# Extra tensor-engine matmuls around the transposes of the attention pipeline, to keep the array clock up

A Trainium2 kernel in raw Bass, reviewed for correctness before it was run.

## The reference

~~~python
import jax, jax.numpy as jnp
from jax import lax
import numpy as np
D_MODEL = 1024
BATCH = 1
SEQ = 512
DEPTH = 2
N_A = DEPTH // 2
N_B = DEPTH - N_A
D_FF = 2816
NORM_EPS = 1e-6
RW_HEAD_DIM = 64
RW_HEADS = D_MODEL // RW_HEAD_DIM
LORA_DECAY = 64
LORA_ICLR = 64
LORA_GATE = 160
RW_GN_EPS = 64e-5
NSA_HEADS = 16
NSA_GROUPS = 4
HEADS_PER_GROUP = NSA_HEADS // NSA_GROUPS
HEAD_DIM = D_MODEL // NSA_HEADS
L_CMP = 32
D_CMP = 16
L_SEL = 64
N_SEL = 16
WINDOW = 512
CMP_HIDDEN = 256
Q_BLK = 32
ROPE_THETA = 10000.0
FORCE_SCORE = 1e6
NEG_INF = -1e30
kernel_name = 'rwkv7_nsa_yoco_macaron'
def rmsnorm(x, g):
    x32 = x.astype(jnp.float32)
    y = x32 * lax.rsqrt(jnp.mean(x32 * x32, axis=-1, keepdims=True) + NORM_EPS)
    return y.astype(x.dtype) * g
def swiglu(x, w_gate, w_up, w_down):
    return (jax.nn.silu(x @ w_gate) * (x @ w_up)) @ w_down
def rope(x, pos):
    half = x.shape[-1] // 2
    inv = ROPE_THETA ** (-jnp.arange(half, dtype=jnp.float32) / half)
    ang = pos.astype(jnp.float32)[:, None] * inv[None, :]
    cos = jnp.cos(ang)[None, :, None, :].astype(x.dtype)
    sin = jnp.sin(ang)[None, :, None, :].astype(x.dtype)
    x1, x2 = x[..., :half], x[..., half:]
    return jnp.concatenate([x1 * cos - x2 * sin, x2 * cos + x1 * sin], axis=-1)
def masked_softmax(logits, mask):
    p = jax.nn.softmax(jnp.where(mask, logits.astype(jnp.float32), NEG_INF), axis=-1)
    return jnp.where(mask, p, 0.0)
def rwkv7_time_mix(x, mu, w_rkv, w0, w_lora_a, w_lora_b, a0, a_lora_a, a_lora_b,
                   g_lora_a, g_lora_b, k_k, k_a, r_k, gn_w, gn_b, w_o):
    B, S, D = x.shape
    H, N = RW_HEADS, RW_HEAD_DIM
    xx = jnp.pad(x, ((0, 0), (1, 0), (0, 0)))[:, :-1] - x
    x_r, x_w, x_k, x_v, x_a, x_g = [x + xx * mu[i] for i in range(6)]
    rkv = jnp.einsum('cbsd,cde->cbse', jnp.stack([x_r, x_k, x_v]), w_rkv)
    r, k, v = rkv[0], rkv[1], rkv[2]
    w = -jax.nn.softplus(-(w0 + jnp.tanh(x_w @ w_lora_a) @ w_lora_b)) - 0.5
    decay = jnp.exp(-jnp.exp(w.astype(jnp.float32)))
    a = jax.nn.sigmoid(a0 + (x_a @ a_lora_a) @ a_lora_b)
    g = jax.nn.sigmoid(x_g @ g_lora_a) @ g_lora_b
    kk = (k * k_k).reshape(B, S, H, N).astype(jnp.float32)
    kk = kk / jnp.maximum(jnp.sqrt(jnp.sum(kk * kk, axis=-1, keepdims=True)), 1e-12)
    k = k * (1.0 + (a - 1.0) * k_a)
    heads = lambda t: t.reshape(B, S, H, N)
    r, k, v, a, decay = heads(r), heads(k), heads(v), heads(a), heads(decay)
    def step(state, inp):
        r_t, w_t, k_t, v_t, kk_t, a_t = inp
        sa = jnp.einsum('bhij,bhj->bhi', state, -kk_t)
        state = (state * w_t[:, :, None, :]
                 + sa[..., None] * (kk_t * a_t)[:, :, None, :]
                 + v_t[..., :, None] * k_t[..., None, :])
        return state, jnp.einsum('bhij,bhj->bhi', state, r_t)
    seq_first = lambda t: jnp.moveaxis(t.astype(jnp.float32), 1, 0)
    state0 = jnp.zeros((B, H, N, N), jnp.float32)
    _, y = lax.scan(step, state0, (seq_first(r), seq_first(decay), seq_first(k),
                                    seq_first(v), seq_first(kk), seq_first(a)))
    y = jnp.moveaxis(y, 0, 1)
    mean = jnp.mean(y, axis=-1, keepdims=True)
    var = jnp.mean((y - mean) ** 2, axis=-1, keepdims=True)
    y = ((y - mean) * lax.rsqrt(var + RW_GN_EPS)).reshape(B, S, D).astype(x.dtype) * gn_w + gn_b
    bonus = jnp.sum(r * k * r_k, axis=-1, keepdims=True) * v
    y = y + bonus.reshape(B, S, D)
    return (y * g) @ w_o
def nsa_shared_kv(x, kv_norm, kv_w, kv_k_norm, cmp_pos_k, cmp_k_w1, cmp_k_w2,
                  cmp_pos_v, cmp_v_w1, cmp_v_w2):
    B, S, _ = x.shape
    G, dh = NSA_GROUPS, HEAD_DIM
    h = rmsnorm(x, kv_norm)
    kv = (h @ kv_w).reshape(B, S, 6, G, dh)
    k_cmp_tok, v_cmp_tok, k_sel, v_sel, k_win, v_win = [kv[:, :, i] for i in range(6)]
    pos = jnp.arange(S)
    k_sel = rope(rmsnorm(k_sel, kv_k_norm[1]), pos)
    k_win = rope(rmsnorm(k_win, kv_k_norm[2]), pos)
    n_cmp = (S - L_CMP) // D_CMP + 1
    idx = jnp.arange(n_cmp)[:, None] * D_CMP + jnp.arange(L_CMP)[None, :]
    def compress(tok, pos_emb, w1, w2):
        blocks = tok[:, idx] + pos_emb[:, None, :]
        blocks = jnp.moveaxis(blocks, 3, 2).reshape(B, n_cmp, G, L_CMP * dh)
        return jax.nn.gelu(blocks @ w1) @ w2
    k_cmp = rmsnorm(compress(k_cmp_tok, cmp_pos_k, cmp_k_w1, cmp_k_w2), kv_k_norm[0])
    v_cmp = compress(v_cmp_tok, cmp_pos_v, cmp_v_w1, cmp_v_w2)
    return k_cmp, v_cmp, k_sel, v_sel, k_win, v_win
def nsa_attention(h, shared, w_q, q_norm, w_o):
    k_cmp, v_cmp, k_sel, v_sel, k_win, v_win = shared
    B, S, _ = h.shape
    H, G, HPG, dh = NSA_HEADS, NSA_GROUPS, HEADS_PER_GROUP, HEAD_DIM
    qg = h @ w_q
    q = rmsnorm(qg[..., :H * dh].reshape(B, S, H, dh), q_norm)
    q_rot = rope(q, jnp.arange(S))
    gates = jax.nn.sigmoid(qg[..., H * dh:].reshape(B, S, H, 3))
    n_blk = S // Q_BLK
    nsel = S // L_SEL
    n_top = min(N_SEL, nsel)
    n_cmp = k_cmp.shape[1]
    scale = dh ** -0.5
    lpad = L_CMP // D_CMP - 1
    stride = L_SEL // D_CMP
    span = stride + lpad
    lim = stride * (nsel - 1) + 1
    rpad = stride * (nsel - 1) + span - lpad - n_cmp
    kb_sel = jnp.transpose(k_sel.reshape(B, nsel, L_SEL, G, dh), (0, 3, 1, 2, 4))
    vb_sel = jnp.transpose(v_sel.reshape(B, nsel, L_SEL, G, dh), (0, 3, 1, 2, 4))
    k_win_pad = jnp.pad(k_win, ((0, 0), (WINDOW, 0), (0, 0), (0, 0)))
    v_win_pad = jnp.pad(v_win, ((0, 0), (WINDOW, 0), (0, 0), (0, 0)))
    cmp_end = jnp.arange(n_cmp) * D_CMP + L_CMP - 1
    blk = jnp.arange(nsel)
    bi = jnp.arange(B)[:, None, None, None]
    gi = jnp.arange(G)[None, None, :, None]
    def to_blocks(t):
        return jnp.moveaxis(t.reshape(B, n_blk, Q_BLK, G, HPG, t.shape[-1]), 1, 0)
    def attend(args):
        qc, qrc, gc, ci = args
        s0 = ci * Q_BLK
        t = s0 + jnp.arange(Q_BLK)
        lc = jnp.einsum('bqghd,bngd->bqghn', qc, k_cmp) * scale
        p_cmp = masked_softmax(lc, (cmp_end[None, :] <= t[:, None])[None, :, None, None, :])
        o_cmp = jnp.einsum('bqghn,bngd->bqghd', p_cmp.astype(v_cmp.dtype), v_cmp)
        imp = jnp.pad(jnp.sum(p_cmp, axis=3), ((0, 0), (0, 0), (0, 0), (lpad, rpad)))
        p_slc = imp[..., 0:lim:stride]
        for o in range(1, span):
            p_slc = p_slc + imp[..., o:o + lim:stride]
        cur = t // L_SEL
        forced = (blk[None, :] == 0) | (blk[None, :] == cur[:, None]) | (blk[None, :] == cur[:, None] - 1)
        future = blk[None, :] * L_SEL > t[:, None]
        score = jnp.where(forced[None, :, None, :], FORCE_SCORE, p_slc)
        score = jnp.where(future[None, :, None, :], -1.0, score)
        _, sel = lax.top_k(score, n_top)
        kg = kb_sel[bi, gi, sel].reshape(B, Q_BLK, G, n_top * L_SEL, dh)
        vg = vb_sel[bi, gi, sel].reshape(B, Q_BLK, G, n_top * L_SEL, dh)
        tok = (sel[..., None] * L_SEL + jnp.arange(L_SEL)).reshape(B, Q_BLK, G, n_top * L_SEL)
        ls = jnp.einsum('bqghd,bqgkd->bqghk', qrc, kg) * scale
        p_sel = masked_softmax(ls, (tok <= t[None, :, None, None])[:, :, :, None, :])
        o_sel = jnp.einsum('bqghk,bqgkd->bqghd', p_sel.astype(vg.dtype), vg)
        kw = lax.dynamic_slice_in_dim(k_win_pad, s0, WINDOW + Q_BLK, axis=1)
        vw = lax.dynamic_slice_in_dim(v_win_pad, s0, WINDOW + Q_BLK, axis=1)
        kpos = s0 - WINDOW + jnp.arange(WINDOW + Q_BLK)
        mw = (kpos[None, :] <= t[:, None]) & (kpos[None, :] > t[:, None] - WINDOW) & (kpos[None, :] >= 0)
        lw = jnp.einsum('bqghd,bkgd->bqghk', qrc, kw) * scale
        p_win = masked_softmax(lw, mw[None, :, None, None, :])
        o_win = jnp.einsum('bqghk,bkgd->bqghd', p_win.astype(vw.dtype), vw)
        return gc[..., 0:1] * o_cmp + gc[..., 1:2] * o_sel + gc[..., 2:3] * o_win
    o = lax.map(attend, (to_blocks(q), to_blocks(q_rot), to_blocks(gates), jnp.arange(n_blk)))
    o = jnp.moveaxis(o, 0, 1).reshape(B, S, H * dh)
    return o @ w_o
def setup_inputs(seed: int = 0) -> dict:
    key = jax.random.key(seed)
    ks = iter(jax.random.split(key, 64))
    nrm = lambda shape, s: jax.random.normal(next(ks), shape, jnp.float32) * s
    uni = lambda shape, lo, hi: jax.random.uniform(next(ks), shape, jnp.float32, lo, hi)
    D, H, dh, G = D_MODEL, NSA_HEADS, HEAD_DIM, NSA_GROUPS
    return {
        'x': nrm((BATCH, SEQ, D), 1.0),
        'norm_ffn1': 1.0 + nrm((DEPTH, D), 0.02),
        'ffn1_w_gate': nrm((DEPTH, D, D_FF), D ** -0.5),
        'ffn1_w_up': nrm((DEPTH, D, D_FF), D ** -0.5),
        'ffn1_w_down': nrm((DEPTH, D_FF, D), D_FF ** -0.5),
        'norm_mix': 1.0 + nrm((DEPTH, D), 0.02),
        'norm_ffn2': 1.0 + nrm((DEPTH, D), 0.02),
        'ffn2_w_gate': nrm((DEPTH, D, D_FF), D ** -0.5),
        'ffn2_w_up': nrm((DEPTH, D, D_FF), D ** -0.5),
        'ffn2_w_down': nrm((DEPTH, D_FF, D), D_FF ** -0.5),
        'rw_mu': uni((N_A, 6, D), 0.0, 1.0),
        'rw_w_rkv': nrm((N_A, 3, D, D), D ** -0.5),
        'rw_w0': uni((N_A, D), -5.0, 1.0),
        'rw_w_lora_a': nrm((N_A, D, LORA_DECAY), D ** -0.5),
        'rw_w_lora_b': nrm((N_A, LORA_DECAY, D), 0.1 * LORA_DECAY ** -0.5),
        'rw_a0': nrm((N_A, D), 0.1),
        'rw_a_lora_a': nrm((N_A, D, LORA_ICLR), D ** -0.5),
        'rw_a_lora_b': nrm((N_A, LORA_ICLR, D), 0.5 * LORA_ICLR ** -0.5),
        'rw_g_lora_a': nrm((N_A, D, LORA_GATE), D ** -0.5),
        'rw_g_lora_b': nrm((N_A, LORA_GATE, D), LORA_GATE ** -0.5),
        'rw_k_k': 0.85 + nrm((N_A, D), 0.05),
        'rw_k_a': 1.0 + nrm((N_A, D), 0.05),
        'rw_r_k': nrm((N_A, RW_HEADS, RW_HEAD_DIM), 0.1),
        'rw_gn_w': 1.0 + nrm((N_A, D), 0.02),
        'rw_gn_b': nrm((N_A, D), 0.02),
        'rw_w_o': nrm((N_A, D, D), D ** -0.5),
        'kv_norm': 1.0 + nrm((D,), 0.02),
        'kv_w': nrm((D, 6 * G * dh), D ** -0.5),
        'kv_k_norm': 1.0 + nrm((3, dh), 0.02),
        'cmp_pos_k': nrm((L_CMP, dh), 0.5),
        'cmp_k_w1': nrm((L_CMP * dh, CMP_HIDDEN), (L_CMP * dh) ** -0.5),
        'cmp_k_w2': nrm((CMP_HIDDEN, dh), CMP_HIDDEN ** -0.5),
        'cmp_pos_v': nrm((L_CMP, dh), 0.5),
        'cmp_v_w1': nrm((L_CMP * dh, CMP_HIDDEN), (L_CMP * dh) ** -0.5),
        'cmp_v_w2': nrm((CMP_HIDDEN, dh), CMP_HIDDEN ** -0.5),
        'nsa_w_q': nrm((N_B, D, H * dh + 3 * H), D ** -0.5),
        'nsa_q_norm': 1.0 + nrm((N_B, dh), 0.02),
        'nsa_w_o': nrm((N_B, H * dh, D), (H * dh) ** -0.5),
    }
def reference(x, norm_ffn1, ffn1_w_gate, ffn1_w_up, ffn1_w_down, norm_mix, norm_ffn2,
              ffn2_w_gate, ffn2_w_up, ffn2_w_down, rw_mu, rw_w_rkv, rw_w0, rw_w_lora_a,
              rw_w_lora_b, rw_a0, rw_a_lora_a, rw_a_lora_b, rw_g_lora_a, rw_g_lora_b,
              rw_k_k, rw_k_a, rw_r_k, rw_gn_w, rw_gn_b, rw_w_o, kv_norm, kv_w, kv_k_norm,
              cmp_pos_k, cmp_k_w1, cmp_k_w2, cmp_pos_v, cmp_v_w1, cmp_v_w2,
              nsa_w_q, nsa_q_norm, nsa_w_o):
    shared = None
    for l in range(DEPTH):
        x = x + 0.5 * swiglu(rmsnorm(x, norm_ffn1[l]), ffn1_w_gate[l], ffn1_w_up[l], ffn1_w_down[l])
        h = rmsnorm(x, norm_mix[l])
        if l < N_A:
            i = l
            x = x + rwkv7_time_mix(h, rw_mu[i], rw_w_rkv[i], rw_w0[i], rw_w_lora_a[i], rw_w_lora_b[i],
                                   rw_a0[i], rw_a_lora_a[i], rw_a_lora_b[i], rw_g_lora_a[i],
                                   rw_g_lora_b[i], rw_k_k[i], rw_k_a[i], rw_r_k[i], rw_gn_w[i],
                                   rw_gn_b[i], rw_w_o[i])
        else:
            i = l - N_A
            x = x + nsa_attention(h, shared, nsa_w_q[i], nsa_q_norm[i], nsa_w_o[i])
        x = x + 0.5 * swiglu(rmsnorm(x, norm_ffn2[l]), ffn2_w_gate[l], ffn2_w_up[l], ffn2_w_down[l])
        if l == N_A - 1:
            shared = nsa_shared_kv(x, kv_norm, kv_w, kv_k_norm, cmp_pos_k, cmp_k_w1, cmp_k_w2,
                                   cmp_pos_v, cmp_v_w1, cmp_v_w2)
    return x
_drawn_inputs = setup_inputs
def setup_inputs(seed=0):
    import zlib
    import numpy as np
    out = dict(_drawn_inputs(seed))
    spreads = {}
    factors = {'norm_ffn1': 4.227,
     'norm_mix': 2.701,
     'norm_ffn2': 5.664,
     'rw_w_lora_a': 8.0,
     'rw_w_lora_b': 8.0,
     'rw_k_k': 3.475,
     'rw_gn_w': 5.846,
     'rw_gn_b': 5.019,
     'kv_norm': 8.0,
     'kv_k_norm': 8.0,
     'nsa_q_norm': 8.0,
     'cmp_pos_v': 4.232}
    for name, (base, spread) in spreads.items():
        noise = np.random.default_rng([zlib.crc32(name.encode()), seed]).standard_normal(out[name].shape)
        drawn = base * np.exp(spread * noise) if base else spread * noise
        out[name] = __import__('jax').numpy.asarray(drawn.astype(out[name].dtype))
    for name, factor in factors.items():
        out[name] = (out[name] * factor).astype(out[name].dtype)
    return out
~~~

## The kernel before

This version passed the check below.

Parts that the change does not touch are left out, as marked.

~~~python
from contextlib import ExitStack
import numpy as np
import concourse.bass as bass
from concourse import mybir
ALU = mybir.AluOpType
ACT = mybir.ActivationFunctionType
AX = mybir.AxisListType
F32 = mybir.dt.float32
F32R = mybir.dt.float32r
P = 128
T = 512
D = 1024
ND = D // P
F = 2816
NF = F // P
KMAX = 8
SLOTS = 4
EPS = 1e-6
GN_EPS = 64e-5
def fp(view):
    return view.bitcast(F32)
VECTORS = ["norm_ffn1", "norm_mix", "norm_ffn2", "kv_norm", "rw_mu", "rw_w0", "rw_a0", "rw_k_k", "rw_k_a",
           "rw_r_k", "rw_gn_w", "rw_gn_b"]
class Core:
    def __init__(self, nc, ctx, ins, consts):
        self.nc, self.ins, self.consts = nc, ins, consts
        sb = lambda name, shape, dt=F32: ctx.enter_context(nc.sbuf_tensor(name, shape, dt))
# ... lines 28 to 42 left out
        self.early = [nc.alloc_semaphore(f"early{j}") for j in range(SLOTS)]
# ... lines 44 to 52 left out
def open_stage(core, ctx, tag, names):
    nc = core.nc
    s = {n: nc.alloc_semaphore(f"{n}_{tag}") for n in names}
    sb = lambda name, shape, dt=F32: ctx.enter_context(nc.sbuf_tensor(f"{name}_{tag}", shape, dt))
    ps = lambda name, shape: ctx.enter_context(nc.psum_tensor(f"{name}_{tag}", shape, F32))
# ... lines 58 to 60 left out
def reuse_ended(core):
    ended = core.ended.pop()
    for sem in ended:
        core.nc.release_semaphore(sem)
# ... lines 65 to 80 left out
def load_unit(sp, s, core, slot, count, source, cols=None):
    sp.wait_ge(s["w_ready"], count + 1)
    k = source.shape[1]
    sp.dma_start(core.raw[:, slot, 0:k, cols or slice(0, source.shape[2])], source).then_inc(s[f"raw{slot}"], 16)
def split_unit(dve, s, core, slot, rounds, count, k, m=P, cols=None):
    nc = core.nc
    if isinstance(count, int) and count < SLOTS:
        dve.wait_ge(core.early[slot], 16 * core.stages)
    else:
        dve.wait_ge(s[f"raw{slot}"], 16 * rounds)
    dve.wait_ge(s["w_free"], count + 1)
    raw, hi, lo = (t[:, slot, 0:k, cols or slice(0, m)] for t in (core.raw, core.whi, core.wlo))
    nc.vector.tensor_copy(hi, raw).then_inc(s["w_hi"], 1)
    dve.wait_ge(s["w_hi"], count + 1)
# ... lines 95 to 101 left out
NORM_SEMS = ["h_hi", "h_lo", "ms_mm", "ms", "rstd", "sq", "sq_sum"]
RING_SEMS = ["raw0", "raw1", "raw2", "raw3", "w_free", "w_hi", "w_ready"]
class Region:
    def __init__(self, core, ctx, tag, wide=(), narrow=(), early=(), over_ring=(), over_h=(), kept=None):
# ... lines 106 to 124 left out
        self.bank = ctx.enter_context(self.nc.psum_tensor(f"bank_{tag}", [P, 8, T], F32))
    def sb(self, name, shape, dt=F32):
        return self.ctx.enter_context(self.nc.sbuf_tensor(f"{name}_{self.tag}", shape, dt))
    def alias(self, *rows):
        with ExitStack() as short:
            return [short.enter_context(self.nc.sbuf_tensor(f"{n}_{self.tag}", shape, dt)) for n, shape, dt in rows]
    def signals(self, tag, names):
        s = {n: self.nc.alloc_semaphore(f"{n}_{tag}") for n in names}
# ... lines 133 to 203 left out
FFN_SEMS = ["gate", "gu_free", "x_done", "a_lo", "a_hi", "act32", "silu", "ready"]
def ffn_first_units(w_gate, w_up):
    return [first_units(w)[j // 2] for j, w in enumerate((w_gate, w_up, w_gate, w_up))]
class Ffn:
# ... lines 208 to 227 left out
    def sync(self, sp, between=None):
        core, ring, unit = self.core, self.region.ring, self.base
        for f0, nf in self.groups:
            skip = 1 if self.first and f0 == 0 else 0
            with sp.Fori(0, nf // 2 - skip) as i:
                for j in range(4):
# ... lines 234 to 236 left out
            unit += 2 * nf
            if between and f0 == 0:
                between(sp)
            with sp.Fori(0, ND // 4) as i:
# ... lines 241 to 247 left out
    def vector(self, dve):
# ... lines 249 to 253 left out
        for f0, nf in self.groups:
# ... lines 255 to 267 left out
            for d in range(ND):
# ... lines 269 to 271 left out
                V.scalar_tensor_tensor(out=core.x[:, d], in0=bank[:, 4 + d % 2], scalar=0.5, in1=core.x[:, d],
                                       op0=ALU.mult, op1=ALU.add).then_inc(s["x_done"], 1)
                if last and d:
                    self.after.vector_tile(dve, d - 1)
                region.split(dve, unit + d + 4)
# ... lines 277 to 372 left out
PASSES = [("r", 0, ND), ("lw", 1, 1), ("k", 2, ND), ("la", 4, 1), ("v", 3, ND), ("lg", 5, 2)]
MAIN = ("r", "k", "v")
MIX_SEMS = ["rstd", "h", "tmp", "mix32", "mix_hi", "mix_lo", "out", "st0", "st1", "pad", "ln"]
# ... lines 376 to 526 left out
PAIR_EVENTS = {
# ... lines 528 to 537 left out
C = 64
NC_ = T // C
NT = T // P
KAPPA = float(np.exp(-0.5))
LEVELS = (2, 4, 8, 16, 32)
LN_SCALE = 2.0 ** 16
W0H, A0H, KK, HKA, OKA, RK, GNW, GNB = range(8)
A0, A1, DB, TB, P0, P1, KB, EB = range(8)
def recurrence(core, tag, rkv, lora, yhi, ylo):
    nc, ins = core.nc, core.ins
    with ExitStack() as ctx:
# ... lines 549 to 607 left out
        HALF = slice(0, NT * C)
# ... lines 609 to 636 left out
        def _(pe):
# ... lines 638 to 664 left out
            def scores(p):
                A = ar[p % 2]
# ... lines 667 to 751 left out
            def outer(p):
                V_, B_, K_ = vtok[p % 2], btok, ktok
# ... lines 754 to 863 left out
        def _(act):
            A = nc.scalar.activation
# ... lines 866 to 1002 left out
        def _(pool):
            G = nc.gpsimd
# ... lines 1005 to 1047 left out
        def _(dve):
            V = nc.vector
            TT = V.tensor_tensor
# ... lines 1051 to 1271 left out
G = 4
KIND = G * C
N_CMP = (T - 32) // 16 + 1
CMP_LEN, CMP_STRIDE, CMP_HIDDEN = 32, 16, 256
NL = CMP_LEN // 2
NH = CMP_HIDDEN // P
NB = G * N_CMP
HEADS_SEMS = ["xt", "sqx", "ss", "ln", "rs", "n", "swapped", "t1", "t2", "rot", "stored", "early", "consts", "gains", "scaled"]
class Heads:
# ... lines 1281 to 1344 left out
    def unit(self, pe, u, between=None):
# ... lines 1346 to 1349 left out
        for k in range(ND):
            if between and k == ND // 2:
                between(pe)
            mm = three_passes(self.core, region.bank[:, u % 4], u % 4, k, region.hi[:, k], region.lo[:, k], k == 0, k == ND - 1)
# ... lines 1354 to 1454 left out
KV_SEMS = ["turned", "copied", "kept", "tok", "pos", "w1", "w2", "blk", "h1", "gelu", "c2", "raw", "sqc", "c_ss", "c_ln", "c_rs",
# ... lines 1456 to 1852 left out
        attend = Attend(region, f"{tag}_a", heads, shared, small[:, P:], spare)
        block = ctx.enter_context(core.nc.Block())
        @block.tensor
        def _(pe):
            pe.sem_inc(region.ring["w_free"], SLOTS)
            add.tensor(pe)
            one_.tensor(pe)
            shared.tensor(pe)
            two.tensor(pe, between=shared.tensor_end)
            attend.credit(pe, *ATTENTION_CREDITS["pe"])
            heads.tensor(pe)
            attend.tensor(pe)
        @block.sync
        def _(sp):
            add.sync(sp)
            clear_ended(sp, ended)
            one_.sync(sp)
            shared.sync(sp, one_, add)
            def between(sp):
                shared.sync_end(sp)
                shared.sync_stored(sp)
                attend.load_masks(sp)
                attend.load(sp, 0)
            two.sync(sp, between=between)
            heads.sync(sp, two)
            sp.wait_ge(region.ring["w_free"], done(heads.base))
            attend.load(sp, 1)
            sp.wait_ge(region.ring["w_ready"], done(len(region.units) - 1))
            load_ahead(sp, core, ahead)
            attend.load(sp, 2)
            attend.load(sp, 3)
        @block.vector
        def _(dve):
            dve.sem_inc(region.ring["w_ready"], SLOTS)
            for stage in (add, one_):
                stage.credit(dve)
            add.vector(dve)
            one_.vector(dve)
            shared.vector(dve, two.norm)
            two.vector(dve)
            attend.credit(dve, *ATTENTION_CREDITS["dve"])
            heads.vector(dve, attend)
            attend.vector(dve)
        @block.scalar
        def _(act):
            add.scalar(act)
            one_.scalar(act)
            shared.scalar(act, two.norm)
            two.scalar(act)
            attend.credit(act, *ATTENTION_CREDITS["act"])
            heads.scalar(act)
            attend.scalar(act)
        @block.gpsimd
        def _(pool):
            add.gpsimd(pool)
            one_.gpsimd(pool)
            shared.gpsimd(pool)
            two.gpsimd(pool)
            heads.gpsimd(pool)
            attend.gpsimd(pool)
    end_stage(core, region.owned)
    return attend.yhi, attend.ylo
def closing(core, tag, yhi, ylo, w_o, weights, gain, out):
    with ExitStack() as ctx:
        region = Region(core, ctx, tag, kept=[P, 2 * ND, T])
        add = Add(region, f"{tag}_o", yhi, ylo, w_o)
        ffn = Ffn(region, *weights)
        add.after = ffn.norm = Norm(region, gain, add.x_ready())
        ffn.after = output = Output(region, ffn, out)
        ended = reuse_ended(core)
        block = ctx.enter_context(core.nc.Block())
        @block.tensor
        def _(pe):
            pe.sem_inc(region.ring["w_free"], SLOTS)
            add.tensor(pe)
            ffn.tensor(pe)
        @block.sync
        def _(sp):
            add.sync(sp)
            clear_ended(sp, ended)
            ffn.sync(sp)
            output.sync(sp)
        @block.vector
        def _(dve):
            dve.sem_inc(region.ring["w_ready"], SLOTS)
            for stage in (add, ffn):
                stage.credit(dve)
            add.vector(dve)
            ffn.vector(dve)
        @block.scalar
        def _(act):
            add.scalar(act)
            ffn.scalar(act)
        @block.gpsimd
        def _(pool):
            add.gpsimd(pool)
            ffn.gpsimd(pool)
def attention_steps():
    steps, turn = [], None
    for group in range(2):
        for pair in range(2):
            for head in range(2):
                steps.append(("cmp", group, pair, head, 0))
                steps += [("main", group, pair, head, t) for t in range(NT)][0:1]
                if turn and head == 0:
                    steps.append(turn)
                steps += [("main", group, pair, head, t) for t in range(1, NT)]
            turn = ("turn", group, pair, 0, 0)
    return steps + [turn]
STEPS = attention_steps()
ATTENTION_EVENTS = {
    "nmax_sel": ("main",), "probs_sel": ("main",),
    "scores": ("cmp", "main"), "masked": ("cmp",), "nmax": ("cmp", "main"), "probs": ("cmp", "main"),
    "turned": ("cmp", "main", "turn"), "copied_v": ("main", "turn"), "copied_a": ("cmp", "main", "turn"),
    "o_mm": ("cmp", "main"), "recip": ("cmp", "main"), "coef": ("cmp", "main"), "o_sel": ("main",), "o": ("cmp", "main"),
}
ATTENTION_CREDITS = {"pe": ("scores", "turned", "o_mm"), "act": ("probs_sel", "probs", "copied_a"),
                     "dve": ("nmax_sel", "masked", "nmax", "copied_v", "recip", "coef", "o_sel", "o")}
ATTENTION_SEMS = ["in0", "in1", "cmp_in0", "cmp_in1", "v_in0", "v_in1", "masks", "sig", "gt", "gates", "split", "rounded"]
U = len(STEPS)
PER_BODY = {e: sum(st[0] in kinds for st in STEPS) for e, kinds in ATTENTION_EVENTS.items()}
class Attend:
    def __init__(self, region, tag, heads, shared, small, osb):
        assert U % 4 == 0
        self.region, self.core, self.nc, self.heads, self.bank = region, region.core, region.core.nc, heads, region.bank
        self.s = region.signals(tag, list(ATTENTION_EVENTS) + ATTENTION_SEMS)
        self.k_rot, self.v_tok, self.k_cmp, self.v_cmp = shared.k_rot, shared.v_tok, shared.k_cmp, shared.v_cmp
        self.yhi, self.ylo = region.over_ring
        q21, khi1, klo1, self.probs, self.pt = region.over_h
        khi0, klo0, kk0, vv0, kc0, vc0, self.causal, self.cmp_neg, self.has_block, self.ident16, self.causal16 = shared.over_src
        _, q20, kk1, vv1, kc1, vc1, self.gates = region.narrow[2]
        self.q2, self.khi, self.klo, self.kk, self.vv, self.kc, self.vc = \
            (q20, q21), (khi0, khi1), (klo0, klo1), (kk0, kk1), (vv0, vv1), (kc0, kc1), (vc0, vc1)
        self.glog = heads.xt[0:48, heads.last % 4]
        at, n = [0], NT * N_CMP
        def take(count):
            at[0] += count
            return small[:, at[0] - count:at[0]]
        self.masked = take(2 * n).rearrange("p (a t n) -> p a t n", a=2, t=NT)
        self.nmax = take(2 * NT).rearrange("p (a t) -> p a t", a=2)
        self.sums, self.rcp, self.coef = (take(4 * NT).rearrange("p (a t) -> p a t", a=4) for _ in range(3))
        self.osb = osb.rearrange("p (a t c) -> p a t c", a=2, t=NT)
    def at(self, eng, i, name, u):
        kinds = ATTENTION_EVENTS[name]
        whole, u = divmod(u, U)
        count = sum(st[0] in kinds for st in STEPS[:u + 1]) + whole * PER_BODY[name]
        eng.wait_ge(self.s[name], i * PER_BODY[name] + (PER_BODY[name] + count))
    def credit(self, eng, *names):
        for name in names:
            eng.sem_inc(self.s[name], PER_BODY[name])
    def load_masks(self, sp):
        for dst, name in ((self.cmp_neg, "c_cmp_neg"), (self.causal, "c_causal"), (self.has_block, "c_has_block")):
            sp.dma_start(dst[:], self.core.consts[name]).then_inc(self.s["masks"], 16)
    def load(self, sp, n):
        s, i, g = self.s, n // 2, n % 2
        last = max(u for u, st in enumerate(STEPS) if st[0] != "turn" and st[1] == g)
        if i:
            self.at(sp, i, "o_mm", last - U)
        keys = self.k_rot.rearrange("(b n d) t -> n d b t", b=2, d=C)[n]
        compressed = self.k_cmp.rearrange("d (n k) -> n d k", k=N_CMP)[n]
        for h in range(2):
            sp.dma_start(self.kk[g][C * h:C * h + C], keys).then_inc(s[f"in{g}"], 16)
        for h in range(2):
            sp.dma_start(self.kc[g][C * h:C * h + C], compressed).then_inc(s[f"cmp_in{g}"], 16)
        src = self.v_cmp.rearrange("(n k) d -> n k d", k=N_CMP)[n]
        sp.dma_start(self.vc[g][:], src).then_inc(s[f"v_in{g}"], 16)
        for b in range(2):
            src = self.v_tok.rearrange("(b e) p (t x d) -> b x e p t d", b=2, x=2, d=C)[b][g][i]
            sp.dma_start(self.vv[g][:, b], src).then_inc(s[f"v_in{g}"], 16)
    def turn_gates(self, pe):
        pe.wait_ge(self.s["sig"], 1)
        for t in range(NT):
            mm = self.nc.tensor.transpose(self.bank[:, 7, t * 48:(t + 1) * 48], self.glog[:, t * P:(t + 1) * P], self.core.ident[0:48, 0:48])
        mm.then_inc(self.s["gt"], 1)
    def scores(self, pe, i, u):
        nc, s, bank = self.nc, self.s, self.bank
        kind, g, pair, head, t = STEPS[u]
        if kind == "turn":
            return
        hp, at0 = slice(C * head, C * head + C), 2 * ((u + 1) % 2)
        if u == 0 or STEPS[u - 1][1] != g and kind == "cmp":
            pe.wait_ge(s[f"cmp_in{g}"], 16 * 2 * (i + 1))
        self.at(pe, i, "probs", u - 2)
        if kind == "cmp":
            for t in range(NT):
                mm = nc.tensor.matmul(bank[:, at0, t * N_CMP:(t + 1) * N_CMP],
                                      self.heads.n[hp, 4 * i + (2 * g + pair), t * P:(t + 1) * P], self.kc[g][hp], start=True, stop=True)
            mm.then_inc(s["scores"], 1)
            return
        n = (t + 1) * P
        if t == 0:
            pe.wait_ge(s["split"], 10 * i + (5 * g + 2 * pair + head + 2))
        if i == 0 and u == 1:
            pe.wait_ge(self.heads.s["xt"], self.heads.last + 1)
        for b in range(2):
            q = self.q2[g][:, 2 * pair + head, t * P:n]
            nc.tensor.matmul(bank[:, at0 + b, 0:n], q, self.khi[g][:, b, 0:n], start=True, stop=False)
            nc.tensor.matmul(bank[:, at0 + b, 0:n], q, self.klo[g][:, b, 0:n], start=False, stop=False)
            mm = nc.tensor.matmul(bank[:, at0 + b, t * P:n], self.ident16[:], self.causal16[:], start=False, stop=True)
        mm.then_inc(s["scores"], 1)
    def turn(self, pe, i, u):
        nc, s, bank = self.nc, self.s, self.bank
        kind, g, pair, head, t = STEPS[u]
        self.at(pe, i, "copied_v", u - 1)
        self.at(pe, i, "copied_a", u - 1)
        if i == 0 and u == 0:
            pe.wait_ge(self.heads.s["ln"], ND)
        if i == 0 and u == 1:
            pe.wait_ge(self.heads.s["t2"], ND - 1)
        if kind == "turn":
            last = max(w for w in range(U) if STEPS[w] == ("main", g, pair, 1, NT - 1))
            self.at(pe, i, "o", last)
            for t in range(NT):
                mm = nc.tensor.transpose(bank[:, 4, t * P:(t + 1) * P], self.osb[:, pair, t], self.core.ident[:])
        elif kind == "cmp":
            self.at(pe, i, "probs", u)
            for t in range(NT):
                mm = nc.tensor.transpose(bank[0:N_CMP, 4, t * P:(t + 1) * P], self.probs[:, u % 2, 0, t * N_CMP:(t + 1) * N_CMP],
                                         self.core.ident[:])
        else:
            for b in range(2):
                self.at(pe, i, "probs_sel" if b == 0 else "probs", u)
                for j in range(t + 1):
                    mm = nc.tensor.transpose(bank[:, 4 + b, j * P:(j + 1) * P], self.probs[:, u % 2, b, j * P:(j + 1) * P],
                                             self.core.ident[:])
        mm.then_inc(s["turned"], 1)
    def weigh(self, pe, i, u):
        nc, s, bank, pt = self.nc, self.s, self.bank, self.pt
        kind, g, pair, head, t = STEPS[u]
        if kind == "turn":
            return
        if u == 0 or STEPS[u - 1][1] != g and kind == "cmp":
            pe.wait_ge(s[f"v_in{g}"], 16 * 3 * (i + 1))
        if i == 0 and u == 0:
            pe.wait_ge(self.heads.s["t2"], ND)
        if i == 0 and u == 1:
            pe.wait_ge(s["gates"], 2)
        self.at(pe, i, "copied_a", u)
        self.at(pe, i, "o", u - 2)
        if kind == "cmp":
            for t in range(NT):
                mm = nc.tensor.matmul(bank[:, 6 + u % 2, t * C:(t + 1) * C], pt[0:N_CMP, u % 2, 0, t * P:(t + 1) * P], self.vc[g][:],
                                      start=True, stop=True)
        else:
            self.at(pe, i, "copied_v", u)
            for b in range(2):
                out = bank[:, 6 + u % 2, b * C:(b + 1) * C]
                for j in range(t + 1):
                    mm = nc.tensor.matmul(out, pt[:, u % 2, b, j * P:(j + 1) * P], self.vv[g][:, b, j], start=(j == 0), stop=(j == t))
        mm.then_inc(s["o_mm"], 1)
    def tensor(self, pe):
        for i in range(2):
            self.scores(pe, i, 0)
            for u in range(U):
                if u + 1 < U:
                    self.scores(pe, i, u + 1)
                if i == 0 and u == 0:
                    self.heads.swap_halves(pe, ND - 1)
                if STEPS[u][0] == "turn":
                    self.weigh(pe, i, u - 1)
                    self.turn(pe, i, u)
                else:
                    self.turn(pe, i, u)
                    if i == 0 and u == 1:
                        self.turn_gates(pe)
                    if u:
                        self.weigh(pe, i, u - 1)
    def exps(self, act, i, u):
        s, A = self.s, self.nc.scalar.activation
        kind, g, pair, head, t = STEPS[u]
        if kind == "turn":
            return
        slot, at0 = u % 2, 2 * ((u + 1) % 2)
        self.at(act, i, "turned", u - 2)
        if kind == "cmp":
            self.at(act, i, "nmax", u)
            for t in range(NT):
                a = A(self.probs[:, slot, 0, t * N_CMP:(t + 1) * N_CMP], self.masked[:, slot, t], ACT.Exp,
                      bias=self.nmax[:, slot, t:t + 1], accum_out=self.sums[:, u % 4, t:t + 1])
        else:
            n = (t + 1) * P
            for b in range(2):
                self.at(act, i, "nmax_sel" if b == 0 else "nmax", u)
                a = A(self.probs[:, slot, b, 0:n], self.bank[:, at0 + b, 0:n], ACT.Exp, bias=self.nmax[:, slot, b:b + 1],
                      accum_out=self.sums[:, u % 4, b:b + 1])
                if b == 0:
                    a.then_inc(s["probs_sel"], 1)
        a.then_inc(s["probs"], 1)
    def copy_scalar(self, act, i, u):
        s, A, bank, pt = self.s, self.nc.scalar.activation, self.bank, self.pt
        kind, g, pair, head, t = STEPS[u]
        self.at(act, i, "turned", u)
        self.at(act, i, "o_mm", u - 2)
        if kind == "turn":
            A(flat(self.yhi[:, one(4 * i + (2 * g + pair))]), bank[:, 4], ACT.Copy).then_inc(s["copied_a"], 1)
        elif kind == "cmp":
            A(pt[0:N_CMP, u % 2, 0], bank[0:N_CMP, 4], ACT.Copy).then_inc(s["copied_a"], 1)
        else:
            n = (t + 1) * P
            A(pt[:, u % 2, 1, 0:n], bank[:, 5, 0:n], ACT.Copy).then_inc(s["copied_a"], 1)
    def scalar(self, act):
        for i in range(2):
            for u in range(U + 1):
                if u < U:
                    self.exps(act, i, u)
                if i == 0 and u == 0:
                    act.wait_ge(self.heads.s["xt"], self.heads.last + 1)
                    self.nc.scalar.activation(self.glog, self.glog, ACT.Tanh, scale=0.5).then_inc(self.s["sig"], 1)
                if u:
                    self.copy_scalar(act, i, u - 1)
    def split_keys(self, eng, unit, n):
        s, g = self.s, n % 2
        eng.wait_ge(s[f"in{g}"], 16 * 2 * (n // 2 + 1))
        if n:
            eng.wait_ge(s["split"], 5 * n)
        unit.tensor_copy(self.khi[g][:], self.kk[g][:]).then_inc(s["rounded"], 1)
        eng.wait_ge(s["rounded"], 5 * n + 1)
        unit.tensor_tensor(self.klo[g][:], self.kk[g][:], fp(self.khi[g][:]), ALU.subtract).then_inc(s["split"], 1)
    def split_heads(self, eng, unit, n, heads):
        s, g = self.s, n % 2
        for h in heads:
            d, own, other = 2 * n + h // 2, slice(C * (h % 2), C * (h % 2) + C), slice(C - C * (h % 2), P - C * (h % 2))
            eng.wait_ge(self.heads.s["rot"], d + 1)
            eng.wait_ge(s["split"], 5 * n + h + 1)
            unit.tensor_copy(self.q2[g][own, h], self.heads.rot[own, d]).then_inc(s["rounded"], 1)
            eng.wait_ge(s["rounded"], 5 * n + h + 2)
            unit.tensor_tensor(self.q2[g][other, h], self.heads.rot[own, d], fp(self.q2[g][own, h]), ALU.subtract).then_inc(s["split"], 1)
    def gpsimd(self, pool):
        pool.wait_ge(self.region.ring["w_free"], done(self.heads.base + self.heads.last))
        for n in range(1, 4):
            self.split_keys(pool, self.nc.gpsimd, n)
            self.split_heads(pool, self.nc.gpsimd, n, range(4))
    def place_masks(self, dve):
        dve.wait_ge(self.s["masks"], 48)
        self.nc.vector.tensor_copy(self.ident16[:], self.core.ident[:])
        self.nc.vector.tensor_copy(self.causal16[:], self.causal[:])
    def place_gates(self, dve):
        s, V = self.s, self.nc.vector
        dve.wait_ge(s["gt"], 1)
        V.tensor_scalar(self.gates[:], self.bank[:, 7, 0:NT * 48].rearrange("p (t g) -> p t g", t=NT), 0.5, 0.5,
                        ALU.mult, ALU.add).then_inc(s["gates"], 1)
        dve.wait_ge(s["gates"], 1)
        V.tensor_scalar(self.gates[:, 0, 0::3], self.gates[:, 0, 0::3], self.has_block[:, 0:1], None, ALU.mult).then_inc(s["gates"], 1)
        dve.wait_ge(s["gates"], 2)
    def maxima(self, dve, i, u):
        s, V, bank = self.s, self.nc.vector, self.bank
        kind, g, pair, head, t = STEPS[u]
        if kind == "turn":
            return
        slot, at0 = u % 2, 2 * ((u + 1) % 2)
        self.at(dve, i, "scores", u)
        if kind == "cmp":
            V.tensor_tensor(self.masked[:, slot], bank[:, at0, 0:NT * N_CMP].rearrange("p (t n) -> p t n", t=NT),
                            self.cmp_neg[:], ALU.add).then_inc(s["masked"], 1)
            self.at(dve, i, "masked", u)
            V.reduce_max(self.nmax[:, slot], self.masked[:, slot], axis=AX.X, negate=True).then_inc(s["nmax"], 1)
        else:
            for b in range(2):
                V.reduce_max(self.nmax[:, slot, b:b + 1], bank[:, at0 + b, 0:(t + 1) * P], axis=AX.X,
                             negate=True).then_inc(s["nmax_sel" if b == 0 else "nmax"], 1)
    def copy_vector(self, dve, i, u):
        s, V, bank = self.s, self.nc.vector, self.bank
        kind, g, pair, head, t = STEPS[u]
        if kind == "turn":
            self.at(dve, i, "copied_a", u)
            pi = one(4 * i + (2 * g + pair))
            V.tensor_tensor(flat(self.ylo[:, pi]), bank[:, 4], flat(fp(self.yhi[:, pi])), ALU.subtract).then_inc(s["copied_v"], 1)
        elif kind == "main":
            self.at(dve, i, "turned", u)
            self.at(dve, i, "o_mm", u - 2)
            n = (t + 1) * P
            V.tensor_copy(self.pt[:, u % 2, 0, 0:n], bank[:, 4, 0:n]).then_inc(s["copied_v"], 1)
    def reciprocals(self, dve, i, u):
        kind, g, pair, head, t = STEPS[u]
        if kind != "turn":
            m = NT if kind == "cmp" else 2
            self.at(dve, i, "probs", u)
            self.nc.vector.reciprocal(self.rcp[:, u % 4, 0:m], self.sums[:, u % 4, 0:m]).then_inc(self.s["recip"], 1)
    def coefficients(self, dve, i, u):
        kind, g, pair, head, t = STEPS[u]
        if kind != "turn":
            m = NT if kind == "cmp" else 2
            h3 = 24 * i + (12 * g + 6 * pair + 3 * head)
            gate = self.gates[:, :, one(h3)].rearrange("p t a -> p (t a)") if kind == "cmp" else self.gates[:, t, bass.ds(h3 + 1, 2)]
            self.at(dve, i, "recip", u)
            self.nc.vector.tensor_tensor(self.coef[:, u % 4, 0:m], self.rcp[:, u % 4, 0:m], gate, ALU.mult).then_inc(self.s["coef"], 1)
    def combine(self, dve, i, u):
        s, V, bank = self.s, self.nc.vector, self.bank
        kind, g, pair, head, t = STEPS[u]
        if kind == "turn":
            return
        c = self.coef[:, u % 4]
        self.at(dve, i, "o_mm", u)
        self.at(dve, i, "o", u - 1)
        self.at(dve, i, "coef", u)
        if kind == "cmp":
            V.tensor_tensor(self.osb[:, pair, :, C * head:C * head + C], bank[:, 6 + u % 2, 0:NT * C].rearrange("p (t d) -> p t d", t=NT),
                            c.rearrange("p (t a) -> p t a", a=1).to_broadcast([P, NT, C]), ALU.mult).then_inc(s["o"], 1)
            return
        o = self.osb[:, pair, t, C * head:C * head + C]
        V.scalar_tensor_tensor(out=o, in0=bank[:, 6 + u % 2, 0:C], scalar=c[:, 0:1], in1=o,
                               op0=ALU.mult, op1=ALU.add).then_inc(s["o_sel"], 1)
        self.at(dve, i, "o_sel", u)
        V.scalar_tensor_tensor(out=o, in0=bank[:, 6 + u % 2, C:2 * C], scalar=c[:, 1:2], in1=o,
                               op0=ALU.mult, op1=ALU.add).then_inc(s["o"], 1)
    def vector(self, dve):
        for i in range(2):
            for u in range(U + 2):
                entering = i == 0 and u < 3
                if u < U:
                    self.maxima(dve, i, u)
                if entering and u == 0:
                    self.heads.normalize(dve, ND - 1)
                if entering and u == 1:
                    for r in (ND - 2, ND - 1):
                        self.heads.rotate_swapped(dve, r)
                late = 1 <= u <= U and STEPS[u - 1][0] == "turn"
                if 1 <= u <= U:
                    self.reciprocals(dve, i, u - 1)
                if 1 <= u <= U and not late:
                    self.copy_vector(dve, i, u - 1)
                if entering and u == 2:
                    self.place_gates(dve)
                    self.coefficients(dve, i, 0)
                if 1 <= u <= U and not (entering and u == 1):
                    self.coefficients(dve, i, u - 1)
                if u >= 2:
                    self.combine(dve, i, u - 2)
                if late:
                    self.copy_vector(dve, i, u - 1)
                if entering and u == 2:
                    for r in (ND - 2, ND - 1):
                        self.heads.rotate_sum(dve, r)
def program(nc, ins, consts, out):
    with ExitStack() as ctx:
        core = Core(nc, ctx, ins, consts)
        scratch = lambda name, *shape: nc.dram_tensor(name, shape, F32).ap()
# ... lines 2290 to 2295 left out
        with ExitStack() as held:
            hold = lambda name, shape, dt=F32: held.enter_context(nc.sbuf_tensor(name, shape, dt))
            lora = {n: hold(f"lora_{n}", [P, c, T]) for n, c in (("wa", 1), ("lg", 2))}
            opening(core, ffn_in(1, 0), "a", ffn_gain(1, 0), rkv, lora, first_units(ins["rw_w_o"][0]))
            with ExitStack() as output:
                yhi, ylo = (output.enter_context(nc.sbuf_tensor(n, [P, ND, T], F32R)) for n in ("y_hi", "y_lo"))
# ... lines 2302 to 2306 left out
def constants():
# ... lines 2308 to 2328 left out
    tables["c_cos"] = np.tile(np.cos(angle), (4, 1))
    tables["c_sin"] = np.tile(np.concatenate([-np.sin(angle), np.sin(angle)]), (2, 1))
    tables["c_swap"] = (a // C == b // C) & ((a - b) % C == half)
    return {n: np.ascontiguousarray(t).astype(np.float32) for n, t in tables.items()}
_INS = ['x', 'norm_ffn1', 'ffn1_w_gate', 'ffn1_w_up', 'ffn1_w_down', 'norm_mix', 'norm_ffn2', 'ffn2_w_gate',
# ... lines 2334 to 2337 left out
def kernel(**inputs):
# ... lines 2339 to 2343 left out
    aps = {n[3:-5]: nc.dram_tensor(n, a.shape, mybir.dt.from_np(a.dtype), kind="ExternalInput").ap()
           for n, a in arrays.items()}
    out = nc.dram_tensor("out_0_dram", (1, T, D), F32, kind="ExternalOutput").ap()
# ... lines 2347 to 2350 left out
~~~

## The change

The attention stage leaves the tensor engine waiting where the pipeline moves to a new head, and after the steps that turn a finished pair of heads. The new method `keep_clock` fills those waits with four full-width matmuls on operands already in SBUF, so that the array's activity monitor does not drop the clock. Their results go to PSUM bank 5, which the compressed step and the turn step do not use for their own transposes. Nothing reads the results, and the next real transposes into the bank overwrite them.

~~~diff
--- before.py
+++ after.py
@@ -2049,11 +2049,18 @@
             nc.tensor.matmul(bank[:, at0 + b, 0:n], q, self.khi[g][:, b, 0:n], start=True, stop=False)
             nc.tensor.matmul(bank[:, at0 + b, 0:n], q, self.klo[g][:, b, 0:n], start=False, stop=False)
             mm = nc.tensor.matmul(bank[:, at0 + b, t * P:n], self.ident16[:], self.causal16[:], start=False, stop=True)
         mm.then_inc(s["scores"], 1)
+    def keep_clock(self, pe, i, u):
+        kind, g = STEPS[u][:2]
+        if u and (kind == "cmp" or kind == "main" and STEPS[u - 1][0] == "turn"):
+            self.at(pe, i, "copied_a", u - 2)
+            for _ in range(4):
+                self.nc.tensor.matmul(self.bank[:, 5], self.q2[g][:, 0, 0:P], self.khi[g][:, 0], start=True, stop=True)
     def turn(self, pe, i, u):
         nc, s, bank = self.nc, self.s, self.bank
         kind, g, pair, head, t = STEPS[u]
+        self.keep_clock(pe, i, u)
         self.at(pe, i, "copied_v", u - 1)
         self.at(pe, i, "copied_a", u - 1)
         if i == 0 and u == 0:
             pe.wait_ge(self.heads.s["ln"], ND)
~~~

## The check

The check is the build for the chip, then a run in the instruction-level simulator with its race detector on. The run must end, and the outputs must be finite and agree with the reference within bounds. The ways it can end:

A. it passes
B. a data race: two accesses to the same memory (SBUF, PSUM or DRAM) that nothing orders, a PSUM bank conflict among them
C. a semaphore race: a wait that different increments can meet, or an increment or clear that is not ordered with a wait and can change what the wait sees
D. deadlock or hang: instructions wait on each other for ever, whether the build finds the cycle, the simulator stops, or the run times out
E. NaN or inf turns up in an output or on the way
F. wrong values: finite, but they differ from the reference by more than the check allows
G. a read of memory that was never written or still holds another tile's data, or an access out of bounds
H. the build refuses the kernel: no space, an operand or instruction that the hardware rules do not allow, or a check of the builder such as low-precision accumulation
I. the chip stops the program with an error

## The review, before the run

**Steps on which the new code fires.** `attention_steps` gives U = 44.
- The cmp steps are u = 0, 5, 10, 16, 21, 27, 32, 38. The turn steps are 12, 23, 34, 43.
- `keep_clock` fires at cmp steps 5, 10, 16, 21, 27, 32, 38, and at main steps 13, 24, 35, which follow a turn. That is ten times per body, over two bodies.

**Bank 5, main after turn (u = 13, 24, 35).**
- Step u-1 is a turn and uses only bank 4.
- The last user of bank 5 is step u-2, a main step with t = 0. Scalar reads it in `A(pt[:, u % 2, 1, 0:n], bank[:, 5, 0:n], ACT.Copy)`, which signals `copied_a` for u-2.
- The wait `self.at(pe, i, "copied_a", u - 2)` covers exactly that read. Safe.

**Bank 5, cmp steps. This is the place that deserves the least trust.**
- At u = 5, step u-1 = 4 is main with t = 3. Its `turn` transposes four blocks into `bank[:, 4 + b, ...]`, so all 512 columns of bank 5 are live.
- Scalar reads them in `copy_scalar(4)` with n = 512 and then signals `copied_a` for step 4.
- `keep_clock(5)` waits only for step 3. In `at`, with a credit of 44, that is `copied_a` >= 44 + 4 = 48. The release of bank 5 needs 49.
- The 49 is waited for by `self.at(pe, i, "copied_a", u - 1)` in `turn`, but that line comes after `self.keep_clock(pe, i, u)`.

**Whether another edge closes the gap.**
- Tensor order is `turn(4)`, `weigh(3)`, `scores(6)`, `keep_clock(5)`.
- `turn(4)` waits for `copied_a` 3 and `probs` 4. `weigh(3)` waits for `copied_a` 3, `copied_v` 3 and `o` 1. `scores(6)` waits for `probs` 4 and a `split` count.
- Scalar order is `exps(4)`, `copy_scalar(3)`, `exps(5)`, `copy_scalar(4)`. None of the tensor waits needs Scalar to go beyond `copy_scalar(3)`. The new wait is already met when it is reached, so it adds no order here.
- The vector-engine waits `o` 1 and `copied_v` 3 do not imply the copy of step 4 either.
- The four 512-column writes of bank 5 and Scalar's 512-column read are therefore unordered. They touch the same bank and the same 128 partitions. The Trainium skill's page "PSUM — Partial Sum Buffer" says that such a pair on different engines is a collision the hardware does not arbitrate.
- Timing does not rescue it. After `turned` for step 4, Tensor has six matmuls of 64 columns and six of 128. Scalar may still have the four activations of `exps(5)` before a copy of roughly 570 ns.
- If Tensor wins, `pt[:, 0, 1]` receives raw query-key products in place of probabilities, and `weigh(4)` uses them. The same gap exists at all seven cmp steps, in both bodies.

**Operands.**
- `q2[g][:, 0]` and `khi[g][:, 0]` are ready. At a cmp step, `scores(u + 1)` has waited for `split` in the same iteration, and the main steps after a turn come later in the same group; at u = 21 the count is 7, which is `klo` plus head 0 of group 1.
- Their rewrite for the next body starts from `load`, which waits for `o_mm` of step 20 or 42. The last new reads are at 16 and 38, before those. Safe.

**Semaphores and deadlock.** The new code increments nothing, so every other count is unchanged. Its wait asks for less than the wait that follows it. No new cycle.

**Build.** The dtypes are the pair already used in `scores`. The output is 512 fp32 columns, one bank, with a 128-column stationary operand. `start=True, stop=True` opens no group, and no accumulation is pending in bank 5.

**Bank 5 afterwards.** The cmp `turn` writes bank 4 only, and the next main step rewrites the columns it reads. Leftover products are never read in order.

**Numerics.** The extra products are finite. Wrong values could follow only from the race, which the detector should report first.

A 3%, B 91%, C 1%, D 1%, E 0.5%, F 2.5%, G 0.5%, H 0.5%, I 0%.

Forecast: B.

## The result

The version failed with a data race.

~~~text
PsumBankConflict: PSUM bank conflict (core 0): Activation READ(bank_b) and the earlier PE WRITE(bank_b) both use PSUM bank 5, partitions 0-31, and nothing orders them: the earlier instruction is PE instruction #10242 and engine Activation is only synchronized with PE instructions through #10228. Two engines may not access one 2048-byte PSUM bank within the same 32-partition quadrant at the same time, reads included and whether or not their bytes overlap (here partitions 0-127 on PE and 0-127 on Activation): the bank is one single-ported RAM per partition and the hardware does not arbitrate. On trn2 the NEFF runs to completion and NRT reports TRAINIUM_NC_ERROR_TYPE_PSUM_COLLISION (NRT_EXEC_COMPLETED_WITH_ERR, code 1004), a colliding read can return corrupted data and a colliding Activation or DVE write is mostly dropped; measured for every pairing of a PE write, an Activation read or write and a DVE read or write in one block, clean across quadrants and across banks. Order the two with a semaphore wait, or put them on different banks. (neuron-cc's scheduler fences such pairs, in a pass concourse does not run; Tile serializes the accesses to each PSUM bank.)
Prior Instruction I-13072 :  PE Matmult out=[dt.float32@bank_b_set+2560:[[4096, 128], [1, 512]]] in=[dt.float32r@khi0_b_set:[[1024, 128], [1, 512]], dt.float32r@q20_b_set:[[2048, 128], [1, 128]]] start_tensor_calc=True stop_tensor_calc=True tile_size=(128, 128) tile_position=(0, 0) 
Current Instruction I-18553 : ACT Activation wait:S[o_mm_b_a]>=43 out=[dt.float32@pt_b_set+512:[[2048, 128], [1, 512]]] in=[dt.float32@bank_b_set+2560:[[4096, 128], [1, 512]], 0, 1, 0] func=ActivationFunctionType.Copy  update:S[copied_a_b_a]++1
~~~

## The repair

A later version passed the same check. Against the failing version:

~~~diff
--- before.py
+++ after.py
@@ -2047,19 +2047,19 @@
         for b in range(2):
             q = self.q2[g][:, 2 * pair + head, t * P:n]
             nc.tensor.matmul(bank[:, at0 + b, 0:n], q, self.khi[g][:, b, 0:n], start=True, stop=False)
             nc.tensor.matmul(bank[:, at0 + b, 0:n], q, self.klo[g][:, b, 0:n], start=False, stop=False)
             mm = nc.tensor.matmul(bank[:, at0 + b, t * P:n], self.ident16[:], self.causal16[:], start=False, stop=True)
         mm.then_inc(s["scores"], 1)
     def keep_clock(self, pe, i, u):
         kind, g = STEPS[u][:2]
         if u and (kind == "cmp" or kind == "main" and STEPS[u - 1][0] == "turn"):
-            self.at(pe, i, "copied_a", u - 2)
+            self.at(pe, i, "copied_a", u - 1 if kind == "cmp" else u - 2)
             for _ in range(4):
                 self.nc.tensor.matmul(self.bank[:, 5], self.q2[g][:, 0, 0:P], self.khi[g][:, 0], start=True, stop=True)
     def turn(self, pe, i, u):
         nc, s, bank = self.nc, self.s, self.bank
         kind, g, pair, head, t = STEPS[u]
         self.keep_clock(pe, i, u)
         self.at(pe, i, "copied_v", u - 1)
         self.at(pe, i, "copied_a", u - 1)
         if i == 0 and u == 0:
~~~

## Why

**The fault.** `keep_clock` writes bank 5 at two kinds of step, and one wait, `self.at(pe, i, "copied_a", u - 2)`, serves both. That wait fits a main step after a turn. It is one step too early for a cmp step.

Every cmp step except u = 0 follows a main step with t = 3. At u = 5 that step is u = 4. Its `turn` puts four transposes into `bank[:, 5]`, and Scalar reads all 512 columns in `copy_scalar(4)` with `A(pt[:, u % 2, 1, 0:n], bank[:, 5, 0:n], ACT.Copy)`. That copy raises `copied_a` for step 4.

All 44 steps raise `copied_a` and the credit is 44. `keep_clock(5)` therefore waits for 44 + 4 = 48, which is the copy of step 3. The copy of step 4 brings the count to 49. The wait for 49 does exist in `turn`, but it comes after `self.keep_clock(pe, i, u)`, so the four matmuls are already issued.

**Reading the message.**
- The Activation instruction carries `wait:S[o_mm_b_a]>=43`. The events of `o_mm` are cmp and main, 40 per body, so the credit is 40. The remaining 3 count steps 0 to 2. `copy_scalar(u)` waits for `o_mm` of u - 2, so u = 4 in the first body. The 512 columns agree with t = 3.
- The PE instruction writes `bank_b_set+2560`. 2560 is 5 × 512, so this is bank 5. It reads `khi0` and `q20`, so g = 0. In the printed code only `keep_clock` sends that pair to bank 5.
- The next call with g = 0 is at u = 10. It lies behind the wait for `copied_a` of step 4 in `turn(5)`. So the named write belongs to the call at u = 5.
- Scalar's wait on `turned` for step 4 orders it after nothing on Tensor later than the transposes of that step. On Tensor, `weigh(3)` with six matmuls and `scores(6)` with six more stand between those transposes and `keep_clock(5)`. That fits the gap from #10228 to #10242. If only matmuls and transposes are numbered, and #10228 is the last transpose, #10242 is the second of the four. The numbering rule is not shown.

**The repair.** The one changed line is `self.at(pe, i, "copied_a", u - 1 if kind == "cmp" else u - 2)`. At u = 5 Tensor now waits for 49, so Scalar's read is complete before the first extra matmul. The same holds at u = 10, 16, 21, 27, 32 and 38 in both bodies, since each follows a main step with t = 3.

The main branch rightly keeps u - 2. At u = 13, 24 and 35, step u - 1 is a turn, which uses bank 4 only, and step u - 2 is the last user of bank 5.

This is a cure and not a silenced check: it adds the missing order. It cannot make a new cycle, because `turn` waits for the same count two lines after the call, and Tensor signals nothing in between.

Moving the call below the two waits in `turn` would order the accesses as well (not run).

**Not settled.** The message shows one conflict, at u = 5 in the first body, so the other six cmp sites, and all seven in the second body, rest on the code. No run shows a wrong value. Whether the extra matmuls keep the clock up, before or after the repair, is not shown.

## On a chip

It would do harm on a chip if the two accesses met: the Trainium skill's page on PSUM says the hardware does not arbitrate, that the run ends with status 1004, and that a colliding read mostly returns wrong data. By the code, Tensor finishing first without any overlap is also harmful, because `pt` would then take query-key products in place of transposed probabilities. No chip run is shown, so how often either happens is open.

## The review in hindsight

The review forecast B and named the instructions that the tool named: the writes of `keep_clock(5)` against `copy_scalar(4)` on bank 5. The deciding step was to list the step table with real indices and ask, for each kind of step, which earlier step last used bank 5. That gave 48 waited for against 49 needed.

The second useful step was to check whether any other wait closed the gap. It went through `turn(4)`, `weigh(3)` and `scores(6)` and found that none needs Scalar beyond `copy_scalar(3)`. The tool's statement that Activation is only synchronized through #10228 adds the other direction, which the review did not argue: Scalar is not ordered after the extra matmuls either. The twelve matmuls the review counted fit the distance to #10242 under the numbering assumed above.

It also held the main-after-turn sites to be safe, and the repair leaves `u - 2` there. No real flaw shows in the review.

## What to carry to other kernels

Matmuls added only for speed still write somewhere, and their scratch PSUM bank needs the same release wait as a real result. When one wait distance serves several kinds of step, list for each kind which step last used the bank and compare the counts. A correct wait that stands after the inserted call does not protect that call. A result that nobody reads can still destroy one that is yet to be read.
